# A change to a kernel

A Trainium2 kernel in raw Bass. Each change is traced through the code before it is run; then its result is given, and at the end why.

## The inputs

From the reference program:

~~~python
D_MODEL = 1024
BATCH = 1
SEQ = 512
DEPTH = 2
CHUNK = 64
N_MIXERS = 2
N_A = (DEPTH + 1) // 2
N_B = DEPTH // 2
N_HEADS_A = 16
HEAD_DIM_A = D_MODEL // N_HEADS_A
Q_BLOCK = 128
D_RNN = D_MODEL
N_BLOCKS_B = 8
BLOCK_B = D_RNN // N_BLOCKS_B
CONV_B = 4
LRU_C = 8.0
D_FF = 2816
CONV_F = 3
D_PLE = 256
LN_EPS = 1e-5
ALPHA = (2.0 * DEPTH) ** 0.25
BETA = (8.0 * DEPTH) ** -0.25
kernel_name = "fox_rglru_deepnorm_convffn_hybrid"
~~~

The reference program's inputs, by name, type and shape:

~~~text
x: float32 [1, 512, 1024]
p: float32 [2, 1, 512, 256]
a_w_in: float32 [1, 1024, 3088]
a_b_f: float32 [1, 16]
a_w_out: float32 [1, 1024, 1024]
b_w_in: float32 [1, 1024, 2048]
b_conv_w: float32 [1, 4, 1024]
b_conv_b: float32 [1, 1024]
b_w_a: float32 [1, 8, 128, 128]
b_b_a: float32 [1, 8, 128]
b_w_i: float32 [1, 8, 128, 128]
b_b_i: float32 [1, 8, 128]
b_lam: float32 [1, 1024]
b_w_out: float32 [1, 1024, 1024]
f_w_up: float32 [2, 1024, 5632]
f_conv_w: float32 [2, 3, 5632]
f_conv_b: float32 [2, 5632]
f_w_down: float32 [2, 2816, 1024]
ln1_g: float32 [2, 1024]
ln1_b: float32 [2, 1024]
ln2_g: float32 [2, 1024]
ln2_b: float32 [2, 1024]
ple_w: float32 [2, 256, 1024]
ple_gate_w: float32 [2, 1024, 1024]
ple_gate_b: float32 [2, 1024]
~~~

## The kernel

This version passes the check below. Parts that the changes do not touch are left out, as marked.

~~~python
from contextlib import ExitStack
import concourse.bass as bass
from concourse import mybir
F32 = mybir.dt.float32
F32R = mybir.dt.float32r
BF16 = mybir.dt.bfloat16
ALU = mybir.AluOpType
ACT = mybir.ActivationFunctionType
AX_X = mybir.AxisListType.X
P = 128
SEQ = 512
D_MODEL = 1024
DEPTH = 2
HEADS = 16
HEAD_DIM = D_MODEL // HEADS
D_FF = 2816
D_PLE = 256
CONV_F = 3
CONV_B = 4
LN_EPS = 1e-5
ALPHA = (2.0 * DEPTH) ** 0.25
KT = D_MODEL // P
FT = D_FF // P
PAIRS = HEADS // 2
QT = SEQ // P
UNIT = KT * P
TOGETHER = 5
OUT_TOGETHER = (5, 7)
SHIFT_TILES = 3
SLOTS = 4
TURN_AT = 2
FIRST_AT = (1, 1, 4, 5, 6)
SECOND_AT = (0, 0, 2, 3, 4)
PARTS_AT = 4
PLE_AT = (1, 3)
EMB_READ = (0, 3, 5, 6, 7, 8, 8, 8, 8, 8)
MASKED = -3.0e38
LOG1P_TERMS = [1.0 / (2 * n + 1) for n in range(9)]
COLS = {}
def _columns():
    at = 0
    for layer in range(DEPTH):
        for name, n in (("ln1_g", KT), ("ln1_b", KT), ("ln2_g", KT), ("ln2_b", KT), ("gate_b", KT),
                        ("conv", 2 * FT * (CONV_F + 1))):
            COLS[name, layer] = at
            at += n
    for name, n in (("rg_conv", KT * (CONV_B + 1)), ("rg_ba", KT), ("rg_bi", KT), ("rg_lam", KT)):
        COLS[name] = at
        at += n
    return at
N_COLS = _columns()
class Phase:
    def __init__(self, slots, iters, widths, first, filled, lead):
        self.slots, self.iters, self.widths, self.first, self.filled, self.lead = (
            slots, iters, widths, first, filled, lead)
    def unit(self, i, r):
        return i * len(self.slots) + (self.first + r)
    def fills(self, i, r):
        s = self.slots[r]
        return i * self.slots.count(s) + (self.filled[s] + self.slots[:r + 1].count(s))
    def slot_free(self, i, r):
        return i * len(self.slots) + (self.first + r + 1 + SLOTS - self.lead[r])
    def done(self, i, r):
        return i * len(self.slots) + (self.first + r + 1 + SLOTS)
def plan():
    whole = [UNIT]
    down = [8 * P, 7 * P, 7 * P]
    want = [("qkv", [0, 1, 2], PAIRS, whole), ("out0", [0, 1, 2, 3], 2, whole),
            ("up0", [0, 1, 2, 3], 2 * FT // 4, whole), ("down0", [0, 1, 2] * 2, KT // 2, down),
            ("ple0", [0, 1], 1, whole), ("gate0", [2, 3, 0, 1], 2, whole),
            ("rg", [2, 3, 0, 1], 2 * KT // 4, whole), ("out1", [2, 3, 0, 1], 2, whole),
            ("up1", [2, 3, 0, 1], 2 * FT // 4, whole), ("down1", [2, 3, 0] * 2, KT // 2, down),
            ("ple1", [2, 3], 1, whole), ("gate1", [0, 1, 2, 3], 2, whole)]
    phases, first, last, filled = {}, 0, [-SLOTS] * SLOTS, [0] * SLOTS
    for name, slots, iters, widths in want:
        lead = [SLOTS] * len(slots)
        before, at = list(filled), first
        for _ in range(iters):
            for r, s in enumerate(slots):
                lead[r] = min(lead[r], at - last[s])
                last[s] = at
                filled[s] += 1
                at += 1
        phases[name] = Phase(slots, iters, (widths * len(slots))[:len(slots)], first, before, lead)
        first = at
    return phases
def hybrid_trunk_kernel(nc, xT, pT, w_square, w_down, w_forget, b_forget, w_lru, columns, outT):
    phases = plan()
    with ExitStack() as ctx:
        def sem(name):
            return ctx.enter_context(nc.semaphore(name))
        start = (nc.sbuf_base + 63) // 64 * 64
        size = 207 * 1024
        ctx.enter_context(nc.sbuf_tensor("arena", [P, size // 4], F32))
        at = [start]
        def place(name, shape, dt, where=None):
            n = 4 if dt != BF16 else 2
            for k in shape[1:]:
                n *= k
            n = (n + 63) // 64 * 64
            where = at if where is None else where
            t = nc.alloc_sbuf_tensor_at(name, shape, dt, offset=where[0])
            where[0] += n
            assert where[0] <= start + size, name
            return t
# ... lines 106 to 171 left out
        a = [next_at]
        next_hi = place("next_hi", [P, KT, SEQ], F32R, a)
        next_lo = place("next_lo", [P, KT, SEQ], F32R, a)
        banks = [ctx.enter_context(nc.psum_tensor(f"bank{n}", [P, SEQ], F32)) for n in range(8)]
        c_dram = nc.dram_tensor("forget_rows", (HEADS, SEQ), F32, kind="Internal").ap()
# ... lines 177 to 181 left out
        consts_set = sem("consts_set")
        x_hi_ready, x_lo_ready = sem("x_hi_ready"), sem("x_lo_ready")
        mix_hi_ready, mix_lo_ready = sem("mix_hi_ready"), sem("mix_lo_ready")
        fg_done, fg_chan, fg_turned, fg_abs, fg_exp, fg_steps, fg_summed, fg_rows = (
# ... lines 186 to 193 left out
        o_read = sem("o_read")
        tile_read = {n: sem(f"{n}_read") for n in phases if n not in ("qkv", "rg")}
        part_sum, shift_done, shift_ready, parts_ready, sum_ready, mean_done, var_done, var_ready = (
            sem(n) for n in ("part_sum", "shift_done", "shift_ready", "parts_ready", "sum_ready", "mean_done",
# ... lines 198 to 207 left out
        lam_exp, lam_abs = sem("lam_exp"), sem("lam_abs")
        rg_first, rg_conv, rg_gates, rg_sig, rg_sqrt, rg_gelu, rg_y = (
            sem(n) for n in ("rg_first", "rg_conv", "rg_gates", "rg_sig", "rg_sqrt", "rg_gelu", "rg_y"))
        rg_x_read, rg_g_read, emb_done = sem("rg_x_read"), sem("rg_g_read"), sem("emb_done")
        stored = sem("stored")
        block = ctx.enter_context(nc.Block())
        def tail(widths, r):
            return sum(widths[:r % 3])
        def one(t, m):
            return t[:, m, :] if isinstance(m, int) else t[:, bass.ds(m, 1), :].rearrange("p a n -> p (a n)")
        def next_tiles(r):
            return ((), (0,), (1,), (2, 3))[r]
        @block.sync
        def _(sp):
# ... lines 222 to 224 left out
            for name, ph in phases.items():
                base = square_first[0]
                n = len(ph.slots)
                with sp.Fori(0, ph.iters) as i:
                    for r, s in enumerate(ph.slots):
                        sp.wait_ge(unit_split, ph.slot_free(i, r))
                        w = ph.widths[r]
                        if name.startswith("down"):
                            c = tail(ph.widths, r)
                            src = w_down[bass.ds(i * (n // 3) + (int(name[-1]) * KT + r // 3), 1), :, c:c + w]
                        else:
                            src = w_square[bass.ds(i * n + (base + r), 1), :, :]
                        sp.dma_start(stage[:, s, 0:w],
                                     src.rearrange("a p n -> (a p) n")).then_inc(unit_loaded[s], 16)
                    if name == "rg":
                        for half in range(2):
                            sp.wait_ge(rg_gates, i * 2 + (half + 1))
# ... lines 242 to 285 left out
        def _(pe):
            pe.sem_inc(unit_used, SLOTS)
            def unit_ready(ph, i, r):
                pe.wait_ge(unit_split, ph.done(i, r))
            def three(out, s, c, m_hi, m_lo, first, last):
                pe.matmul(out, w_hi[:, s, c:c + P], m_hi, start=first, stop=False)
                pe.matmul(out, w_hi[:, s, c:c + P], m_lo, start=False, stop=False)
                return pe.matmul(out, w_lo[:, s, c:c + P], m_hi, start=False, stop=last)
            def whole_tile(ph, i, r, bank, hi, lo, beside={}):
                unit_ready(ph, i, r)
                for k in range(KT):
                    if k - 1 in beside:
                        beside[k - 1]()
                    mm = three(banks[bank][:], ph.slots[r], k * P, hi[:, k, :], lo[:, k, :], k == 0, k == KT - 1)
                mm.then_inc(unit_used, 1)
            def norm_shift(n):
                pe.wait_ge(part_sum, n + 1)
                pe.matmul(banks[6][:], shift_of[:], part_total[:], start=True, stop=True).then_inc(shift_done, 1)
            def token_sums(c, src, weights, start, stop):
                for t in range(QT):
                    mm = pe.matmul(banks[6][:, c + t:c + t + 1], src[:, t * P:(t + 1) * P], weights,
                                   start=start and t == 0, stop=stop, skip_group_check=True)
                return mm
            def norm_parts(n, step):
                if step == 0:
                    pe.wait_ge(parts_ready, n + 1)
                    pe.matmul(banks[7][:], mean_of[:], total[:], start=True, stop=False)
                    token_sums(0, shift, less_shift[:], True, False)
                if step == 1:
                    token_sums(0, total, mean_of[:, 0:1], False, False)
                if step == 2:
                    token_sums(QT, squares, mean_of[:, 0:1], False, False)
            def norm_sums(n):
                pe.wait_ge(sum_ready, n + 1)
                pe.matmul(banks[7][:], mean_of[:], x[:, KT - 1, :], start=False, stop=True).then_inc(mean_done, 1)
                token_sums(0, x[:, KT - 1, :], mean_of[:, 0:1], False, True)
                pe.wait_ge(square_done, (n + 1) * KT)
                token_sums(QT, dist[:, (KT - 1) % 2, :], mean_of[:, 0:1], False, True).then_inc(var_done, 1)
            def norm_spread(n):
                for t in range(QT):
                    pe.wait_ge(diag_ready, n * QT + t + 1)
                    mm = pe.matmul(banks[6][:, t * P:(t + 1) * P], mean_of[:], dist[:, 0, t * P:(t + 1) * P],
                                   start=True, stop=True, skip_group_check=True)
                mm.then_inc(spread_done, 1)
# ... lines 330 to 335 left out
            def turn_forget():
                pe.wait_ge(consts_set, 1)
                pe.wait_ge(fg_chan, 1)
                for t in range(QT):
                    mm = pe.transpose(banks[6][:, t * HEADS:(t + 1) * HEADS], z_chan[:, t * P:(t + 1) * P],
                                      ident[0:HEADS, 0:HEADS])
                mm.then_inc(fg_turned, 1)
            def sum_forget():
                pe.wait_ge(fg_steps, 1)
                for t in range(QT):
                    mm = pe.matmul(banks[7][0:HEADS, t * P:SEQ], fg[:, 5, t * HEADS:(t + 1) * HEADS],
                                   up_to[:, 0:SEQ - t * P], start=(t == 0), stop=(t == QT - 1),
                                   skip_group_check=True)
                mm.then_inc(fg_summed, 1)
            qkv = phases["qkv"]
            S_AT = [(3, 384), (4, 0), (3, 0), (2, 0)]
            def project(j, r, bank, beside={}):
                whole_tile(qkv, j, r, bank, x_hi, x_lo, beside)
            def scores(j, h):
                pe.wait_ge(exp_ready, j * 8 + (h * 4))
# ... lines 356 to 367 left out
            PT_AT = [(5, 0), (6, 0), (5, 0), (5, 256)]
            def turn_probs(j, h, step):
                if step == 0:
                    pe.wait_ge(probs_ready, j * 2 + (h + 1))
                pe.wait_ge(pt_read, j * 6 + (h * 3 + max(step, 1)))
                for kt in ((0,), (1,), (2, 3))[step]:
                    bank, c = PT_AT[kt]
                    for t in range(kt, QT):
                        a0 = (t * (t + 1) // 2 + kt) * P
                        mm = pe.transpose(banks[bank][:, c + (t - kt) * P:c + (t - kt + 1) * P],
                                          probs[:, h, a0:a0 + P], ident[:])
                mm.then_inc(pt_done, 1)
            def sum_values(j, h, tiles):
                if h == 0 and tiles[0] == 0:
                    pe.wait_ge(vt_read, j + 1)
                for kt in tiles:
                    w, c0 = (QT - kt) * P, sum(QT - t for t in range(kt)) * P
                    pe.wait_ge(pt_read, j * 6 + (h * 3 + min(kt, 2) + 2))
                    mm = pe.matmul(banks[7][h * HEAD_DIM:(h + 1) * HEAD_DIM, kt * P:SEQ],
                                   v_tok[:, kt, h * HEAD_DIM:(h + 1) * HEAD_DIM], probs_t[:, c0:c0 + w],
                                   start=(kt == 0), stop=(kt == QT - 1), skip_group_check=True)
                if tiles[-1] == QT - 1:
                    mm.then_inc(pv_done, 1)
            def turn_values(j):
                pe.wait_ge(kv_read, j * 2 + 2)
                pe.wait_ge(o_read, j + 1)
                for t in range(QT):
                    mm = pe.transpose(banks[7][:, t * P:(t + 1) * P], v_chan[:, t * P:(t + 1) * P], ident[:])
                mm.then_inc(vt_done, 1)
            def head(j, h, at):
                steps = (lambda: turn_probs(j, h, 0), lambda: turn_probs(j, h, 1),
                         lambda: turn_probs(j, h, 2), lambda: sum_values(j, h, (0, 1)),
                         lambda: sum_values(j, h, (2, 3)))
                beside = {}
                for k, step in zip(at, steps):
                    beside.setdefault(k, []).append(step)
                return {k: (lambda todo=todo: [step() for step in todo]) for k, todo in beside.items()}
            pe.wait_ge(x_lo_ready, KT)
            project(0, 0, 0, {1: turn_forget})
            project(0, 1, 1, {3: sum_forget})
            pe.wait_ge(q_read, 1)
            project(0, 2, 0)
            with pe.Fori(1, PAIRS) as j:
                scores(j - 1, 0)
                pe.wait_ge(kv_read, j * 2)
                project(j, 0, 0, {TURN_AT: lambda: turn_values(j - 1)})
                scores(j - 1, 1)
                project(j, 1, 1, head(j - 1, 0, FIRST_AT))
                pe.wait_ge(q_read, j + 1)
                project(j, 2, 0, head(j - 1, 1, SECOND_AT))
            EARLY_OUT = [(k, r) for r in range(3) for k in range(KT - 1)]
            def early_out(r, beside):
                unit_ready(phases["out0"], 0, r)
                for k, _ in EARLY_OUT[:KT - 1]:
                    if r == 0:
                        pe.wait_ge(mix_lo_ready, k + 1)
                    three(banks[r][:], phases["out0"].slots[r], k * P, mix_hi[:, k, :], mix_lo[:, k, :],
                          k == 0, False)
                    if k in beside:
                        beside[k]()
            scores(PAIRS - 1, 0)
            pe.wait_ge(kv_read, PAIRS * 2)
            early_out(0, {TURN_AT: lambda: turn_values(PAIRS - 1)})
            scores(PAIRS - 1, 1)
            early_out(1, head(PAIRS - 1, 0, FIRST_AT))
            pe.wait_ge(exp_ready, PAIRS * 8)
            early_out(2, head(PAIRS - 1, 1, SECOND_AT))
            def square_phase(name, hi, lo, ready, count, together, wide, between=None, bank_free=None, started=(),
# ... lines 436 to 456 left out
                with pe.Fori(1, ph.iters) as i:
                    for r in range(4):
                        pe.wait_ge(tile_read[name], i * 4 + (r + 1))
                        whole_tile(ph, i, r, r, hi, lo, beside_last if r == 3 else {})
            def down_tile(name, layer, i, half, beside={}):
                ph = phases[name]
                pe.wait_ge(tile_read[name], i * 2 + (half + 1))
                k = 0
                for part in range(3):
                    r = half * 3 + part
                    unit_ready(ph, i, r)
                    for c in range(ph.widths[r] // P):
                        if k >= FT - 4:
                            pe.wait_ge(h_lo_ready, layer * FT + 2 + k + 1)
                        if k - 1 in beside:
                            beside[k - 1]()
                        mm = three(banks[half][:], ph.slots[r], c * P, h_hi[:, k, :], h_lo[:, k, :],
                                   k == 0, k == FT - 1)
                        k += 1
                    mm.then_inc(unit_used, 1)
            def down_rounds(name, layer, a, b):
                with pe.Fori(a, b) as i:
                    for half in range(2):
                        down_tile(name, layer, i, half)
            def ple_tiles(name, layer, a, b):
                ph = phases[name]
                for m in range(a, b):
                    r, c = m // 4, m % 4
                    if c == 0:
                        unit_ready(ph, 0, r)
                    pe.wait_ge(p_lo_ready, (layer + 1) * 2)
                    if m >= 4:
                        pe.wait_ge(tile_read[name], m - 3)
                    for k in range(2):
                        mm = three(banks[2 + m % 4][:], ph.slots[r], (c * 2 + k) * P, p_hi[:, k, :], p_lo[:, k, :],
                                   k == 0, k == 1)
                    mm.then_inc(emb_done, 1)
                    if c == 3:
                        pe.wait_ge(emb_done, layer * KT + m + 1)
                        pe.sem_inc(unit_used, 1)
                if b == KT:
                    pe.wait_ge(tile_read[name], KT - 2)
            def rest_of_layer(layer):
                square_phase(f"out{layer}", mix_hi, mix_lo, mix_lo_ready, layer * KT,
                             OUT_TOGETHER[layer], 4, lambda: norm_shift(2 * layer), rg_bank_free if layer else None, () if layer else EARLY_OUT,
                             {PARTS_AT + step: (lambda step=step: norm_parts(2 * layer, step)) for step in range(3)})
                norm_sums(2 * layer)
                norm_spread(2 * layer)
                square_phase(f"up{layer}", x_hi, x_lo, x_lo_ready, (layer * 3 + 1) * KT, KT, 3)
                pe.wait_ge(tile_read[f"up{layer}"], 4 + 2 * FT - 2)
                down_rounds(f"down{layer}", layer, 0, KT // 4)
                norm_shift(2 * layer + 1)
                down_rounds(f"down{layer}", layer, KT // 4, KT // 2 - 1)
                down_tile(f"down{layer}", layer, KT // 2 - 1, 0)
                down_tile(f"down{layer}", layer, KT // 2 - 1, 1,
                          {2 * KT - 4 + 2 * step: (lambda step=step: norm_parts(2 * layer + 1, step)) for step in range(3)})
                ple_tiles(f"ple{layer}", layer, 0, PLE_AT[0])
                norm_sums(2 * layer + 1)
                ple_tiles(f"ple{layer}", layer, PLE_AT[0], PLE_AT[1])
                norm_spread(2 * layer + 1)
                ple_tiles(f"ple{layer}", layer, PLE_AT[1], KT)
                square_phase(f"gate{layer}", x_hi, x_lo, x_lo_ready, (layer * 3 + 2) * KT, KT, 3)
            def rg_bank_free(r):
                pe.wait_ge((rg_x_read, rg_g_read)[r // 2], KT + 1 + r % 2)
            rest_of_layer(0)
            rg = phases["rg"]
            pe.sem_inc(rg_gates, 2)
            def rg_gate_products(i, half):
                pe.wait_ge(rg_conv, i * 2 + (half + 1))
                pe.wait_ge(lru_w_loaded[half], (i + 1) * 16)
                pe.wait_ge(rg_sig, i * 2 + (half + 1))
                pe.matmul(banks[4 + half * 2][:], w_ai[:, half, 0:P], conv_x[:, half, :], start=True, stop=True)
                pe.matmul(banks[5 + half * 2][:], w_ai[:, half, P:2 * P], conv_x[:, half, :], start=True,
                          stop=True).then_inc(rg_gates, 1)
            def rg_round(i, first):
                for r in range(4):
                    if first:
                        pe.wait_ge(tile_read["gate0"], 4 + KT - 3 + r)
                    if r == 0 and first:
                        pe.wait_ge(x_lo_ready, 3 * KT + 1)
                    pe.wait_ge((rg_x_read, rg_g_read)[r // 2], i * 2 + (r % 2 + 1))
                    whole_tile(rg, i, r, r, next_hi, next_lo,
                               {k: (lambda k=k: pe.wait_ge(x_lo_ready, 3 * KT + k + 2)) for k in range(KT - 1)}
                               if first and r == 0 else {})
                    if r == 2:
                        rg_gate_products(i, 0)
                        rg_gate_products(i, 1)
            rg_round(0, True)
            with pe.Fori(1, rg.iters) as i:
                rg_round(i, False)
            rest_of_layer(1)
        @block.vector
        def _(dve):
            def log1p_twice(q, e, den, q2, acc):
                dve.tensor_scalar(den, e, 2.0, None, ALU.add)
                dve.drain()
                dve.reciprocal(q2, den)
                dve.drain()
                dve.tensor_tensor(q, e, q2, ALU.mult)
                dve.drain()
                dve.tensor_tensor(q2, q, q, ALU.mult)
                dve.drain()
                dve.tensor_scalar(acc, q2, LOG1P_TERMS[-1], None, ALU.mult)
                dve.drain()
                for c in LOG1P_TERMS[-2:0:-1]:
                    dve.scalar_tensor_tensor(acc, acc, c, q2, ALU.add, ALU.mult)
                    dve.drain()
                dve.scalar_tensor_tensor(acc, acc, LOG1P_TERMS[0], q, ALU.add, ALU.mult)
                dve.drain()
            def norm_tile(n, m):
                xm = x[:, m, :]
                dve.tensor_tensor(dist[:, m % 2, :], xm, shift[:], ALU.subtract).then_inc(dist_ready, 1)
            def layer_norm(n, layer, g):
                def center(m):
                    dve.tensor_tensor(x[:, m, :], x[:, m, :], banks[7][:], ALU.subtract)
                dve.wait_ge(mean_done, n + 1)
                center(0)
                center(1)
                dve.wait_ge(var_done, n + 1)
                dve.tensor_copy(norm_stat[:, 0:QT], banks[6][:, 0:QT])
                dve.drain()
                dve.tensor_tensor(norm_stat[:, 0:QT], banks[6][:, 0:QT], norm_stat[:, 0:QT], ALU.mult)
                dve.drain()
                dve.tensor_tensor(norm_stat[:, QT:2 * QT], banks[6][:, QT:2 * QT], norm_stat[:, 0:QT],
                                  ALU.subtract).then_inc(var_ready, 1)
                center(2)
                dve.wait_ge(dev_ready, n + 1)
                dve.reciprocal(norm_stat[:, 0:QT], norm_stat[:, QT:2 * QT])
                dve.drain()
                for t in range(QT):
                    dve.tensor_scalar(dist[:, 0, t * P:(t + 1) * P], ident[:], norm_stat[:, t:t + 1],
                                      float(D_MODEL), ALU.mult, ALU.mult).then_inc(diag_ready, 1)
                center(3)
                dve.drain()
                dve.wait_ge(spread_done, n + 1)
                for m in range(KT + 1):
                    if m < KT:
                        c = COLS[g, layer] + m
                        dve.scalar_tensor_tensor(x[:, m, :], x[:, m, :], cols[:, c:c + 1], banks[6][:],
                                                 ALU.mult, ALU.mult).then_inc(scaled, 1)
                    if m + 4 < KT:
                        center(m + 4)
                    if m > 0:
                        dve.wait_ge(x_hi_ready, (x_round[0] * KT) + m)
                        dve.tensor_tensor(x_lo[:, m - 1, :], x[:, m - 1, :], x_hi[:, m - 1, :].bitcast(F32),
                                          ALU.subtract).then_inc(x_lo_ready, 1)
                    dve.drain()
                x_round[0] += 1
            x_round = [0]
            def residual_phase(name, n, per_round, units):
                ph = phases[name]
                def residual(i, r, add_from, add_to):
                    dve.wait_ge(unit_used, ph.done(i, (r + 1) * units - 1))
                    xm = x[:, bass.ds(i * per_round + r, 1), :].rearrange("p a n -> p (a n)") \
                        if not isinstance(i, int) else x[:, i * per_round + r, :]
                    dve.scalar_tensor_tensor(xm, xm, ALPHA, banks[r][:], ALU.mult,
                                             ALU.add).then_inc(tile_read[name], 1)
                    dve.drain()
                    if add_from is not None:
                        dve.tensor_tensor(add_to, add_from, xm, ALU.add)
                def add_square(m, first):
                    dve.wait_ge(square_done, n * KT + m + 1)
                    if first:
                        dve.tensor_copy(squares[:], dist[:, 0, :])
                    else:
                        dve.tensor_tensor(squares[:], squares[:], dist[:, m % 2, :], ALU.add)
                    dve.drain()
# ... lines 624 to 642 left out
            for m in range(KT):
                dve.wait_ge(x_hi_ready, m + 1)
                dve.tensor_tensor(x_lo[:, m, :], x[:, m, :], x_hi[:, m, :].bitcast(F32),
                                  ALU.subtract).then_inc(x_lo_ready, 1)
            x_round[0] = 1
            dve.wait_ge(fg_done, 1)
# ... lines 649 to 665 left out
            def queries(j):
                dve.wait_ge(unit_used, phases["qkv"].done(j, 0))
                dve.wait_ge(s_done, j * 2)
                for h in range(2):
                    dve.tensor_scalar(q_ext[0:HEAD_DIM, h, :], banks[0][h * HEAD_DIM:(h + 1) * HEAD_DIM, :],
                                      HEAD_DIM ** -0.5, None, ALU.mult)
                dve.drain()
                dve.sem_inc(q_read, 1)
            def maxima(j, h):
                dve.wait_ge(s_done, j * 2 + (h + 1))
                for t, (bank, c) in ((3, (2, 0)), (2, (3, 0)), (0, (3, 384)), (1, (4, 0))):
                    mx = dve.tensor_reduce(stat[:, h, t:t + 1], banks[bank][:, c:c + (t + 1) * P], AX_X, ALU.max,
                                           negate=True)
                    mx.then_inc(max_ready, 1)
            def normalise(j, h):
                dve.wait_ge(exp_ready, j * 8 + (h * 4 + 4))
                dve.reciprocal(stat[:, h, 8:12], stat[:, h, 4:8])
                dve.drain()
                for t in range(QT):
                    a0, w = t * (t + 1) // 2 * P, (t + 1) * P
                    nm = dve.tensor_scalar(probs[:, h, a0:a0 + w], probs[:, h, a0:a0 + w],
                                           stat[:, h, 8 + t:9 + t], None, ALU.mult)
                dve.drain()
                dve.sem_inc(probs_ready, 1)
            def mixed(j):
                dve.wait_ge(mix_hi_ready, j + 1)
                lo = mix_lo[:, bass.ds(j, 1), :].rearrange("p a n -> p (a n)")
                hi = mix_hi[:, bass.ds(j, 1), :].rearrange("p a n -> p (a n)")
                dve.tensor_tensor(lo, banks[7][:], hi.bitcast(F32), ALU.subtract)
                dve.drain()
                dve.sem_inc(mix_lo_ready, 1)
                dve.sem_inc(o_read, 1)
# ... lines 698 to 720 left out
            normalise(PAIRS - 1, 0)
            maxima(PAIRS - 1, 1)
            normalise(PAIRS - 1, 1)
            mixed(PAIRS - 1)
            def conv_ffn(layer):
                name = f"up{layer}"
                base = COLS["conv", layer]
                with dve.Fori(0, FT // 2) as i:
                    for half in range(2):
                        for part in (1, 0):
                            r = half * 2 + part
                            c = (i * 4 + r) * (CONV_F + 1) + base
                            t = tmp[:, r, :]
                            dve.wait_ge(conv_first, layer * 2 * FT + i * 4 + (half * 2 + (2 - part)))
                            dve.scalar_tensor_tensor(t[:, 1:SEQ], banks[r][:, 0:SEQ - 1], cols[:, bass.ds(c + 1, 1)],
                                                     t[:, 1:SEQ], ALU.mult, ALU.add)
                            dve.drain()
                            dve.scalar_tensor_tensor(t[:, 2:SEQ], banks[r][:, 0:SEQ - 2], cols[:, bass.ds(c, 1)],
                                                     t[:, 2:SEQ], ALU.mult, ALU.add).then_inc(conv_done, 1)
                            dve.wait_ge(conv_done, layer * 2 * FT + i * 4 + (half * 2 + (2 - part)))
                        dve.sem_inc(tile_read[name], 2)
                        n = layer * FT + i * 2 + (half + 1)
                        dve.wait_ge(gelu_done, n)
                        dve.tensor_tensor(tmp[:, half * 2, :], tmp[:, half * 2, :], tmp[:, half * 2 + 1, :],
                                          ALU.mult).then_inc(h_ready, 1)
                        dve.wait_ge(h_hi_ready, n)
                        lo = h_lo[:, bass.ds(i * 2 + half, 1), :].rearrange("p a n -> p (a n)")
                        hi = h_hi[:, bass.ds(i * 2 + half, 1), :].rearrange("p a n -> p (a n)")
                        dve.tensor_tensor(lo, tmp[:, half * 2, :], hi.bitcast(F32), ALU.subtract)\
                            .then_inc(h_lo_ready, 1)
            def embed(layer):
                for k in range(2):
                    dve.wait_ge(p_hi_ready, layer * 2 + k + 1)
                    dve.tensor_tensor(p_lo[:, k, :], p_in[:, k, :], p_hi[:, k, :].bitcast(F32),
                                      ALU.subtract).then_inc(p_lo_ready, 1)
            def gate(layer):
                last = layer == DEPTH - 1
                with dve.Fori(0, 2) as i:
                    for r in range(4):
                        m = i * 4 + r
                        xm = x[:, bass.ds(m, 1), :].rearrange("p a n -> p (a n)")
                        dve.wait_ge(gated, i * 4 + (layer * KT + r + 1))
                        dve.tensor_tensor(tmp[:, r, :], tmp[:, r, :],
                                          emb[:, bass.ds(m, 1), :].rearrange("p a n -> p (a n)"), ALU.mult)
                        dve.drain()
                        dve.tensor_tensor(xm, xm, tmp[:, r, :], ALU.add).then_inc(emb_added, 1)
                        dve.drain()
                        if not last:
                            for m in next_tiles(r):
                                dve.wait_ge(x_hi_ready, i * 4 + (x_round[0] * KT + m + 1))
                                dve.tensor_tensor(one(next_lo, i * 4 + m), one(x, i * 4 + m),
                                                  one(next_hi, i * 4 + m).bitcast(F32),
                                                  ALU.subtract).then_inc(x_lo_ready, 1)
                x_round[0] += not last
            def rest_of_layer(layer):
                residual_phase(f"out{layer}", 2 * layer, 4, 1)
                dve.sem_inc(tile_read[f"up{layer}"], 4)
                layer_norm(2 * layer, layer, "ln1_g")
                dve.sem_inc(tile_read[f"down{layer}"], 2)
                conv_ffn(layer)
                embed(layer)
                residual_phase(f"down{layer}", 2 * layer + 1, 2, 3)
                layer_norm(2 * layer + 1, layer, "ln2_g")
                gate(layer)
            dve.sem_inc(h_lo_ready, 2)
            dve.sem_inc(emb_added, 4)
            for layer in range(DEPTH):
                dve.sem_inc(tile_read[f"out{layer}"], 4)
            rest_of_layer(0)
            dve.sem_inc(rg_x_read, 2)
            def rg_convolve(i, half):
                c = (i * 2 + half) * (CONV_B + 1) + COLS["rg_conv"]
                dve.wait_ge(rg_first, i * 2 + (half + 1))
                for lag in range(1, CONV_B):
                    dve.scalar_tensor_tensor(conv_x[:, half, lag:SEQ], banks[half][:, 0:SEQ - lag],
                                             cols[:, bass.ds(c + (CONV_B - 1 - lag), 1)],
                                             conv_x[:, half, lag:SEQ], ALU.mult, ALU.add)
                    dve.drain()
                dve.sem_inc(rg_x_read, 1)
                dve.sem_inc(rg_conv, 1)
            def rg_input(i, half):
                dve.wait_ge(rg_sig, i * 2 + (half + 3))
                dve.tensor_tensor(gate_i[:, half, :], gate_i[:, half, :], conv_x[:, half, :], ALU.mult)
            def rg_scan(i, half):
                dve.wait_ge(rg_sqrt, i * 2 + (half + 1))
                dve.scalar_tensor_tensor(drive[:], decay[:, half, :], 1.0, half_t[:, half, :], ALU.add, ALU.mult)
                dve.drain()
                dve.tensor_tensor(drive[:], drive[:], gate_i[:, half, :], ALU.mult)
                dve.drain()
                dve.tensor_tensor_scan(state[:, half, :], decay[:, half, :], drive[:], 0.0, ALU.mult, ALU.add)
                dve.drain()
            def rg_output(i, half):
                dve.wait_ge(rg_gelu, i * 2 + (half + 1))
                dve.tensor_tensor(state[:, half, :], state[:, half, :], gelu_g[:, half, :],
                                  ALU.mult).then_inc(rg_y, 1)
            def rg_low(i, half):
                dve.wait_ge(mix_hi_ready, i * 2 + (half + 1 + KT))
                m = i * 2 + half
                dve.tensor_tensor(one(mix_lo, m), state[:, half, :], one(mix_hi, m).bitcast(F32),
                                  ALU.subtract).then_inc(mix_lo_ready, 1)
            with dve.Fori(0, KT // 2) as i:
                for step in (rg_convolve, rg_input, rg_scan, rg_output, rg_low):
                    for half in range(2):
                        step(i, half)
            rest_of_layer(1)
        @block.scalar
        def _(act):
            x_round = [0]
            def norm_squares(n):
                act.wait_ge(shift_done, n + 1)
                act.copy(shift[:], banks[6][:]).then_inc(shift_ready, 1)
                for m in range(KT):
                    act.wait_ge(dist_ready, n * KT + m + 1)
                    act.activation(dist[:, m % 2, :], dist[:, m % 2, :], ACT.Square).then_inc(square_done, 1)
            def layer_norm(n, layer, b, beside=None):
                act.wait_ge(var_ready, n + 1)
                act.activation(norm_stat[:, QT:2 * QT], norm_stat[:, QT:2 * QT], ACT.Sqrt,
                               bias=LN_EPS).then_inc(dev_ready, 1)
                if beside is not None:
                    beside(-1)
                for m in range(KT):
                    c = COLS[b, layer] + m
                    act.wait_ge(scaled, n * KT + m + 1)
                    act.activation(x_hi[:, m, :], x[:, m, :], ACT.Identity, bias=cols[:, c:c + 1])
                    act.activation(x[:, m, :], x[:, m, :], ACT.Identity,
                                   bias=cols[:, c:c + 1]).then_inc(x_hi_ready, 1)
                    if beside is not None:
                        beside(m)
            act.dma_start(wf[:], w_forget).then_inc(fg_w_loaded, 16)
            act.dma_start(bf[:], b_forget).then_inc(fg_w_loaded, 16)
            for n in range(KT // 4, KT // 2):
                act.dma_start(x[:, 2 * n:2 * n + 2, :], xT[:, 2 * n:2 * n + 2, :]).then_inc(x_loaded[n], 16)
            act.dma_start(cols[:], columns).then_inc(cols_loaded, 16)
            for m in range(KT):
                if m % 2 == 0:
# ... lines 856 to 867 left out
            def keys(j, scored):
                act.wait_ge(unit_used, phases["qkv"].done(j, 1))
                if scored:
                    act.wait_ge(s_done, j * 2)
                act.dma_start(k_ext[HEAD_DIM:HEAD_DIM + 1, :, :],
                              c_dram.rearrange("(j h) n -> j h n", h=2)[bass.ds(j, 1), :, :]).then_inc(row_loaded, 16)
                for h in range(2):
                    act.copy(k_ext[0:HEAD_DIM, h, :], banks[1][h * HEAD_DIM:(h + 1) * HEAD_DIM, :])
                act.drain()
                act.sem_inc(kv_read, 1)
            def values(j, turned):
                act.wait_ge(unit_used, phases["qkv"].done(j, 2))
                if turned:
                    act.wait_ge(vt_done, j)
                act.copy(v_chan[:], banks[0][:]).then_inc(kv_read, 1)
            def token_values(j):
                act.wait_ge(vt_done, j + 1)
                act.copy(v_tok[:].rearrange("p t c -> p (t c)"), banks[7][:]).then_inc(vt_read, 1)
            def exponentials(j, h, weighed):
                if weighed:
                    act.wait_ge(pt_done, j * 6 - (3 - h * 3))
                for n, (t, (bank, c)) in enumerate(((3, (2, 0)), (2, (3, 0)), (0, (3, 384)), (1, (4, 0)))):
                    act.wait_ge(max_ready, j * 8 + (h * 4 + max(n + 1, 3 if n in (1, 2) else 0)))
                    a0, w = t * (t + 1) // 2 * P, (t + 1) * P
                    act.activation(probs[:, h, a0:a0 + w], banks[bank][:, c:c + w], ACT.Exp,
                                   bias=stat[:, h, t:t + 1], accum_out=stat[:, h, 4 + t:5 + t])
                    act.drain()
                    act.sem_inc(exp_ready, 1)
            def turned_probs(j, h, weighed):
                for step, (bank, a0, w) in enumerate(((5, 0, 512), (6, 512, 384), (5, 896, 384))):
                    act.wait_ge(pt_done, j * 6 + (h * 3 + step + 1))
                    if step == 0 and weighed:
                        act.wait_ge(pv_done, j * 2 + h)
                    act.copy(probs_t[:, a0:a0 + w], banks[bank][:, 0:w]).then_inc(pt_read, 1)
            def outputs(j):
                act.wait_ge(pv_done, j * 2 + 2)
                act.copy(mix_hi[:, bass.ds(j, 1), :].rearrange("p a n -> p (a n)"), banks[7][:])\
                    .then_inc(mix_hi_ready, 1)
            def attend(j, j_next, project_it, first):
                exponentials(j, 0, not first)
                token_values(j)
                exponentials(j, 1, not first)
                turned_probs(j, 0, not first)
                if project_it:
                    keys(j_next, True)
                turned_probs(j, 1, True)
                outputs(j)
                if project_it:
                    values(j_next, True)
            act.sem_inc(pt_read, 1)
            keys(0, False)
            values(0, False)
            attend(0, 1, True, True)
            with act.Fori(2, PAIRS) as j:
                attend(j - 1, j, True, False)
            attend(PAIRS - 1, None, False, False)
            def conv_ffn(layer):
                name = f"up{layer}"
                base = COLS["conv", layer]
                with act.Fori(0, FT // 2) as i:
                    for half in range(2):
                        act.wait_ge(unit_used, phases[name].done(i, half * 2 + 1))
                        act.wait_ge(h_lo_ready, i * 2 + (layer * FT + half + 1))
                        for part in (1, 0):
                            r = half * 2 + part
                            c = (i * 4 + r) * (CONV_F + 1) + base
                            act.activation(tmp[:, r, :], banks[r][:], ACT.Identity, bias=cols[:, bass.ds(c + 3, 1)],
                                           scale=cols[:, bass.ds(c + 2, 1)]).then_inc(conv_first, 1)
                        act.wait_ge(conv_done, i * 4 + (layer * 2 * FT + half * 2 + 1))
                        act.activation(tmp[:, half * 2 + 1, :], tmp[:, half * 2 + 1, :],
                                       ACT.Gelu_apprx_tanh).then_inc(gelu_done, 1)
                        act.wait_ge(h_ready, i * 2 + (layer * FT + half + 1))
                        act.copy(h_hi[:, bass.ds(i * 2 + half, 1), :].rearrange("p a n -> p (a n)"),
                                 tmp[:, half * 2, :]).then_inc(h_hi_ready, 1)
            def embedding_input(layer):
                act.wait_ge(unit_used, phases[f"up{layer}"].done(2 * FT // 4 - 1, 3))
                act.wait_ge(h_lo_ready, layer * FT + 2 + FT)
                act.dma_start(p_in[:], pT[layer]).then_inc(p_loaded, 16)
                act.wait_ge(p_loaded, 16 * (layer + 1))
                for k in range(2):
                    act.copy(p_hi[:, k, :], p_in[:, k, :]).then_inc(p_hi_ready, 1)
            def embedding(layer, a, b):
                for m in range(a, b):
                    act.wait_ge(emb_done, layer * KT + m + 1)
                    act.copy(emb[:, m, :], banks[2 + m % 4][:]).then_inc(tile_read[f"ple{layer}"], 1)
            def gate(layer):
                name = f"gate{layer}"
                with act.Fori(0, 2) as i:
                    for r in range(4):
                        act.wait_ge(unit_used, phases[name].done(i, r))
                        act.wait_ge(emb_added, i * 4 + (layer * KT + r + 1))
                        act.activation(tmp[:, r, :], banks[r][:], ACT.Sigmoid,
                                       bias=cols[:, bass.ds(i * 4 + (COLS["gate_b", layer] + r), 1)])\
                            .then_inc(gated, 1)
                        act.drain()
                        act.sem_inc(tile_read[name], 1)
                        if layer < DEPTH - 1:
                            for m in next_tiles(r):
                                act.wait_ge(emb_added, i * 4 + (4 + layer * KT + m + 1))
                                act.copy(one(next_hi, i * 4 + m), one(x, i * 4 + m)).then_inc(x_hi_ready, 1)
            def rest_of_layer(layer):
                norm_squares(2 * layer)
                layer_norm(2 * layer, layer, "ln1_b")
                conv_ffn(layer)
                embedding_input(layer)
                norm_squares(2 * layer + 1)
                act.sem_inc(tile_read[f"gate{layer}"], 4)
                layer_norm(2 * layer + 1, layer, "ln2_b",
                           lambda m: embedding(layer, EMB_READ[m + 1], EMB_READ[m + 2]))
                gate(layer)
            rest_of_layer(0)
            act.wait_ge(lam_abs, 2)
            act.sem_inc(rg_sig, 2)
            act.sem_inc(rg_g_read, 2)
            rg = phases["rg"]
            def col(c):
                return cols[:, c:c + 1] if isinstance(c, int) else cols[:, bass.ds(c, 1)]
            def rg_blocks(i, reused):
                if reused:
                    act.wait_ge(rg_y, i * 2)
                for half in range(2):
                    c = (i * 2 + half) * (CONV_B + 1) + COLS["rg_conv"]
                    act.wait_ge(unit_used, rg.done(i, half))
                    act.activation(conv_x[:, half, :], banks[half][:], ACT.Identity, bias=col(c + CONV_B),
                                   scale=col(c + (CONV_B - 1))).then_inc(rg_first, 1)
                for half in range(2):
                    m = i * 2 + half
                    act.wait_ge(rg_gates, m + 3)
                    act.activation(gate_r[:, half, :], banks[4 + half * 2][:], ACT.Sigmoid,
                                   bias=col(m + COLS["rg_ba"]))
                    act.activation(gate_i[:, half, :], banks[5 + half * 2][:], ACT.Sigmoid,
                                   bias=col(m + COLS["rg_bi"]))
                    act.drain()
                    act.sem_inc(rg_sig, 1)
                for half in range(2):
                    at = bass.ds(i * 2 + half, 1) if not isinstance(i, int) else slice(half, half + 1)
                    act.activation(decay[:, half, :], gate_r[:, half, :], ACT.Exp, scale=lam4[:, 0, at])
                    act.activation(half_t[:, half, :], gate_r[:, half, :], ACT.Tanh, scale=lam4[:, 5, at])
                act.drain()
                for half in range(2):
                    act.activation(half_t[:, half, :], half_t[:, half, :], ACT.Sqrt).then_inc(rg_sqrt, 1)
                for half in range(2):
                    act.wait_ge(unit_used, rg.done(i, 2 + half))
                    act.activation(gelu_g[:, half, :], banks[2 + half][:], ACT.Gelu_apprx_tanh).then_inc(rg_gelu, 1)
                    act.drain()
                    act.sem_inc(rg_g_read, 1)
                for half in range(2):
                    act.wait_ge(rg_y, i * 2 + (half + 1))
                    act.copy(one(mix_hi, i * 2 + half), state[:, half, :]).then_inc(mix_hi_ready, 1)
            rg_blocks(0, False)
            with act.Fori(1, rg.iters) as i:
                rg_blocks(i, True)
            rest_of_layer(1)
def _tiles(w):
    k, n = w.shape[0] // P, w.shape[1] // P
    return w.reshape(k, P, n, P).transpose(2, 1, 0, 3).reshape(n, P, k * P)
def _per_channel(v):
    return v.reshape(-1, P).T
def kernel(**inputs):
    import numpy as np
    import concourse.bacc as bacc
    from concourse.bass_utils import run_bass_kernel_spmd
    g = {k: np.asarray(v) for k, v in inputs.items()}
    w_in = g["a_w_in"][0]
    q, k, v = (_tiles(w_in[:, n * D_MODEL:(n + 1) * D_MODEL]) for n in range(3))
    square = [t for j in range(PAIRS) for t in (q[j], k[j], v[j])] + list(_tiles(g["a_w_out"][0]))
    def rest(layer):
        up = _tiles(g["f_w_up"][layer])
        out = [up[half * FT + j] for j in range(FT) for half in range(2)]
        ple = _tiles(g["ple_w"][layer])
        out += [np.concatenate([ple[4 * n + c] for c in range(4)], axis=1) for n in range(2)]
        return out + list(_tiles(g["ple_gate_w"][layer]))
    square += rest(0)
    rg = _tiles(g["b_w_in"][0])
    square += [rg[part * KT + 2 * i + half] for i in range(KT // 2) for part in range(2) for half in range(2)]
    square += list(_tiles(g["b_w_out"][0])) + rest(1)
    columns = []
    for layer in range(DEPTH):
        for name in ("ln1_g", "ln1_b", "ln2_g", "ln2_b", "ple_gate_b"):
# ... lines 1047 to 1066 left out
    ins = [nc.dram_tensor(n, a.shape, F32, kind="ExternalInput").ap() for n, a in arrays.items()]
    out = nc.dram_tensor("outT", (KT, P, SEQ), F32, kind="ExternalOutput").ap()
# ... lines 1069 to 1072 left out
~~~

## The check

Each version is built for the chip and then run in the instruction-level simulator with its race detector on. The run must end, and the outputs must be finite and agree with the reference within bounds. A version can fail by a data race, a semaphore race, a deadlock, NaN or inf, wrong values, a read of memory that it has not written, or a refusal by the build. The simulator fills memory that was never written with NaN and refuses most reads of bytes that still belong to an earlier tile.

## Change 1, to the kernel above

~~~diff
--- before.py
+++ after.py
@@ -32,6 +32,7 @@
 FIRST_AT = (1, 1, 4, 5, 6)
 SECOND_AT = (0, 0, 2, 3, 4)
 PARTS_AT = 4
+GATES_AT = (1, 4)
 PLE_AT = (1, 3)
 EMB_READ = (0, 3, 5, 6, 7, 8, 8, 8, 8, 8)
 MASKED = -3.0e38
@@ -535,12 +536,12 @@
                     if r == 0 and first:
                         pe.wait_ge(x_lo_ready, 3 * KT + 1)
                     pe.wait_ge((rg_x_read, rg_g_read)[r // 2], i * 2 + (r % 2 + 1))
-                    whole_tile(rg, i, r, r, next_hi, next_lo,
-                               {k: (lambda k=k: pe.wait_ge(x_lo_ready, 3 * KT + k + 2)) for k in range(KT - 1)}
-                               if first and r == 0 else {})
+                    beside = {}
+                    if first and r == 0:
+                        beside = {k: (lambda k=k: pe.wait_ge(x_lo_ready, 3 * KT + k + 2)) for k in range(KT - 1)}
                     if r == 2:
-                        rg_gate_products(i, 0)
-                        rg_gate_products(i, 1)
+                        beside = {GATES_AT[half]: (lambda half=half: rg_gate_products(i, half)) for half in range(2)}
+                    whole_tile(rg, i, r, r, next_hi, next_lo, beside)
             rg_round(0, True)
             with pe.Fori(1, rg.iters) as i:
                 rg_round(i, False)
@@ -783,11 +784,11 @@
                 layer_norm(2 * layer + 1, layer, "ln2_g")
                 gate(layer)
             dve.sem_inc(h_lo_ready, 2)
+            dve.sem_inc(rg_x_read, 2)
             dve.sem_inc(emb_added, 4)
             for layer in range(DEPTH):
                 dve.sem_inc(tile_read[f"out{layer}"], 4)
             rest_of_layer(0)
-            dve.sem_inc(rg_x_read, 2)
             def rg_convolve(i, half):
                 c = (i * 2 + half) * (CONV_B + 1) + COLS["rg_conv"]
                 dve.wait_ge(rg_first, i * 2 + (half + 1))
@@ -975,10 +976,10 @@
                 layer_norm(2 * layer + 1, layer, "ln2_b",
                            lambda m: embedding(layer, EMB_READ[m + 1], EMB_READ[m + 2]))
                 gate(layer)
+            act.sem_inc(rg_sig, 2)
+            act.sem_inc(rg_g_read, 2)
             rest_of_layer(0)
             act.wait_ge(lam_abs, 2)
-            act.sem_inc(rg_sig, 2)
-            act.sem_inc(rg_g_read, 2)
             rg = phases["rg"]
             def col(c):
                 return cols[:, c:c + 1] if isinstance(c, int) else cols[:, bass.ds(c, 1)]
~~~

### Trace

1. Hunks in order.
 - `GATES_AT = (1, 4)` is a new constant.
 - In `rg_round`, the two `rg_gate_products` calls move from after the r=2 tile to inside it. They touch banks 4-7, `w_ai`, `conv_x` and `rg_gates`, beside open bank 2.
 - In DVE, `sem_inc(rg_x_read, 2)` moves before `rest_of_layer(0)`.
 - In ACT, `sem_inc(rg_sig, 2)` and `sem_inc(rg_g_read, 2)` move before `rest_of_layer(0)` and before `wait_ge(lam_abs, 2)`.

2. Are both steps emitted? `whole_tile` runs `if k - 1 in beside: beside[k - 1]()`, so key 1 fires before k=2 and key 4 before k=5. Both are under KT=8. `half=half` is bound as a default, and `i` is used within the same call. At r=0 in the first round the wait dictionary is as before. All four tiles still call `whole_tile`, so `unit_used` rises by 4 per round. Closed.

3. Does the interleaving harm bank 2's sum? Bank 2 gets `start` at k=0 only. The gates use `banks[4 + half * 2]` and `banks[5 + half * 2]`, which are 4, 5, 6 and 7. The Trainium skill's PSUM page confines a `first_mm` clear to the output's own bank and quadrants, so bank 2 keeps its bits. Stationary operands are passed in each matmul, so the next `three` names its own weights again. Closed.

4. Can the PE now wait for something that needs r=2 finished? `rg_conv >= i*2+half+1` needs `rg_convolve`, which needs `rg_first`. ACT gives that after `unit_used >= rg.done(i, half)`, the tiles r=0 and r=1 only. In round 1, ACT first waits `rg_y >= 2`. That needs the gelu of round 0, hence `done(0, 2)` and `done(0, 3)`, both earlier on the PE. DVE reaches `rg_convolve(1, 0)` after `rg_low(0, 1)`, which needs ACT's `mix_hi_ready` from round 0. Round 3 has the same shape. No cycle there.

5. Does `lru_w_loaded[half] >= (i+1)*16` depend on r=2? SP issues the round's four unit loads first. Load (i,3) waits `slot_free(i, 3)`; the slots [2,3,0,1] repeat those of gate0, so lead is 4 and the wait concerns the split of unit (i-1,3). Part of the splitter and the weight load itself are left out; the printed counts ask for no use of (i,2). Then SP waits `rg_gates >= i*2+half+1`: 1 and 2 at i=0, from `pe.sem_inc(rg_gates, 2)`; 3 and 4 at i=1, from round 0's products; 7 and 8 at i=3, from round 2's. Closed.

6. With `rg_sig` at 2 from the start, who guards banks 4-7 in round 0? Banks 4 and 5 last served `embedding` m=6 and 7, read by ACT; `ple_tiles` waits only KT-2=6 reads. The products wait `rg_conv >= 1`, which follows `rg_first`, which ACT issues after `gate(0)` with its `act.drain()`. So those reads are finished. Banks 6 and 7 were last read by DVE in `layer_norm`. `rg_conv` is incremented after later DVE work and a `dve.drain()`. Closed by `pe.wait_ge(rg_conv, ...)`.
 For round 1, `rg_sig >= 3` and 4 still mean the first sigmoids are drained, since the initial total is unchanged.

7. With `rg_x_read` and `rg_g_read` early, who guards banks 0-3 in round 0? `tile_read["gate0"] >= 4 + KT - 3 + r` asks 9, 10, 11 and 12. With 4 initial increments, 9 means five gate tiles read, including the second use of bank 0; 12 covers bank 3. ACT adds each after `drain`. Operands: `next_lo` tile 0 needs `x_lo_ready >= 25`; before k=7 the r=0 tile waits 32, and DVE makes each only after `x_hi_ready`. All tiles are therefore present without the old implicit wait.

8. Do the moved increments create a semaphore race? `rg_x_read` is incremented by DVE only; `rg_sig` and `rg_g_read` by ACT only, in the printed lines. The seeds precede later increments on the same queue, with drains between. Later thresholds, `rg_sig >= i*2+half+3` and `rg_bank_free` at KT+1 and KT+2, see the same totals. `lam_abs` is still waited before ACT reads `lam4`.

9. Is `conv_x` stable during the earlier products? ACT's next overwrite waits `rg_y >= i*2`, after `rg_input`, which follows the sigmoids, which wait `rg_gates >= m+3`. Closed. The added instructions are the same matmuls, with no new operand kind.

10. The riskiest new access is the round 0 product into banks 4-7 without the late `rg_sig` seed; `pe.wait_ge(rg_conv, i * 2 + (half + 1))` orders it. No fault remains in the printed lines. The forecast is a pass, with slight doubt from the omitted splitter lines.

Verdict before the run: it passes the check (chance of passing: 90 in 100).

### Result

The version passed the check.

## Why change 1 passed

A near version deadlocked:

~~~text
DeadlockException: Deadlock detected!
simulate(): machine quiescent with 9 timeline(s) still parked — deadlock:
  Core 0: ACT waits for PE, PE waits for ACT.
  The program has branches, so an instruction said to be still to come may never run.
  Core 0: ACT is stuck at I-6431 (Activation, kernel.py:997): rg_gates (Sem181) is 3 and must be >= 4. PE I-3194 (Matmult, kernel.py:530) would add 1, but comes 13 instructions after I-3175, where PE is stuck.
[cut]
~~~

From that version to this one:

~~~diff
--- before.py
+++ after.py
@@ -33,5 +33,5 @@
 SECOND_AT = (0, 0, 2, 3, 4)
 PARTS_AT = 4
-GATES_AT = (2, 7)
+GATES_AT = (1, 4)
 PLE_AT = (1, 3)
 EMB_READ = (0, 3, 5, 6, 7, 8, 8, 8, 8, 8)
~~~

The change could most easily break in whether both gate products are emitted at all. `whole_tile` tests `if k - 1 in beside` for k = 0 to 7, so only keys -1 to 6 are ever called. With `GATES_AT = (1, 4)`, half 0 is issued before k=2 and half 1 before k=5, so each round adds 2 to `rg_gates`.

In the near version, `GATES_AT = (2, 7)` leaves key 7 unused, and half 1 is never emitted. `pe.sem_inc(rg_gates, 2)` plus half 0 gives 3. ACT's second sigmoid pair in round 0 waits `m + 3` = 4, which is the printed "rg_gates (Sem181) is 3 and must be >= 4". The PE matmul named as adding 1 is likely round 1's half 0. The PE is likely parked before it, at round 1's r=2, waiting for `rg_g_read` >= 3, which ACT gives only after its sigmoids. The message names the two engines but not that PE wait.

The rule comes from the code: in `whole_tile`, a dictionary key outside -1 to KT - 2 drops its callback silently. The early seeds stay safe because `rg_conv` still orders round 0's products after the earlier bank reads, and `tile_read["gate0"]` still guards banks 0 to 3.

On a chip. No chip run of this version is shown, and a pass in the simulator leaves that open.

The trace in hindsight. The forecast was right. Step 2 decided it: it derived that key 1 fires before k=2 and key 4 before k=5, the fact on which the near version fails. Its "Both are under KT=8" holds for those k values; the limit for the keys themselves is 6, which the step did not spell out. Step 10 ranked the `rg_conv` ordering as riskiest, while the near run shows emission as the sharper edge.

Step 5 rested partly on the left-out splitter and weight load, and the bank account in steps 6 and 7 leans on the partly left-out `square_phase`. The pass settles these doubts for the simulator's run only.

To carry over. When work is moved into a loop through a dictionary keyed by iteration, check each key against the values the loop really looks up (here -1 to KT - 2), and recount the semaphore that a dropped callback would have incremented.
